# A change to a kernel

A Trainium2 kernel in Tile. Each change is traced through the code before it is run; then its result is given, and at the end why.

## The inputs

From the reference program:

~~~python
D_MODEL = 2048
BATCH = 1
SEQ = 256
DEPTH = 2
CHUNK = 64
N_META = 16
DN_ALPHA = (2 * DEPTH) ** 0.25
DN_BETA = (8 * DEPTH) ** -0.25
LN_EPS = 1e-5
RMS_EPS = 1e-6
S5_WIDTH = D_MODEL // 2
S5_GROUP = 16
S5_GROUPS = S5_WIDTH // S5_GROUP
S5_STATE = 64
MLA_HEADS = D_MODEL // 256
MLA_NOPE = 128
MLA_ROPE = 64
MLA_V = 128
MLA_Q_RANK = D_MODEL // 4
MLA_KV_RANK = D_MODEL // 8
ROPE_BASE = 10000.0
Q_BLOCK = 128
L0_IN = S5_WIDTH + MLA_Q_RANK + MLA_KV_RANK + MLA_ROPE
L0_MIX = S5_WIDTH + MLA_HEADS * MLA_V
SSD_INNER = 2 * D_MODEL
SSD_HEAD_DIM = 64
SSD_HEADS = SSD_INNER // SSD_HEAD_DIM
SSD_GROUPS = 8
SSD_HPG = SSD_HEADS // SSD_GROUPS
SSD_STATE = 128
SSD_CONV = 4
SSD_BLOCK = 128
SSD_CONV_DIM = SSD_INNER + 2 * SSD_GROUPS * SSD_STATE
L1_IN = SSD_INNER + SSD_CONV_DIM + SSD_HEADS
FFN_HIDDEN = -(-(8 * D_MODEL) // (3 * 256)) * 256
kernel_name = "hybrid_s5_mla_ssd_deepnorm_encoder"
_first_inputs = setup_inputs
_narrow_inputs = setup_inputs
~~~

The reference program's inputs, by name, type and shape:

~~~text
x: float32 [1, 256, 2048]
meta_tokens: float32 [16, 2048]
l0_w_in: float32 [2048, 1856]
l0_s5_log_dt: float32 [64]
l0_s5_a_re: float32 [64, 64]
l0_s5_a_im: float32 [64, 64]
l0_s5_b_re: float32 [64, 64, 16]
l0_s5_b_im: float32 [64, 64, 16]
l0_s5_c_re: float32 [64, 16, 64]
l0_s5_c_im: float32 [64, 16, 64]
l0_s5_d: float32 [1024]
l0_s5_w_glu: float32 [1024, 1024]
l0_mla_q_norm: float32 [512]
l0_mla_w_uq: float32 [512, 1536]
l0_mla_kv_norm: float32 [256]
l0_mla_w_ukv: float32 [256, 2048]
l0_w_out: float32 [2048, 2048]
l0_ln1_g: float32 [2048]
l0_ln1_b: float32 [2048]
l0_ffn_w_gate: float32 [2048, 5632]
l0_ffn_w_up: float32 [2048, 5632]
l0_ffn_w_down: float32 [5632, 2048]
l0_ln2_g: float32 [2048]
l0_ln2_b: float32 [2048]
l1_w_in: float32 [2048, 10304]
l1_conv_w: float32 [4, 6144]
l1_conv_b: float32 [6144]
l1_dt_bias: float32 [64]
l1_a_log: float32 [64]
l1_d: float32 [64]
l1_norm_g: float32 [4096]
l1_w_out: float32 [4096, 2048]
l1_ln1_g: float32 [2048]
l1_ln1_b: float32 [2048]
l1_ffn_w_gate: float32 [2048, 5632]
l1_ffn_w_up: float32 [2048, 5632]
l1_ffn_w_down: float32 [5632, 2048]
l1_ln2_g: float32 [2048]
l1_ln2_b: float32 [2048]
~~~

## The kernel

This version passes the check below. Parts that the changes do not touch are left out, as marked.

~~~python
import math
import numpy as np
import concourse.bass as bass
import concourse.tile as tile
from concourse import mybir
F32 = mybir.dt.float32
F32R = mybir.dt.float32r
I32 = mybir.dt.int32
AF = mybir.ActivationFunctionType
ALU = mybir.AluOpType
AX = mybir.AxisListType
PSUM = bass.MemoryType.PSUM
DRAM = bass.MemoryType.DRAM
P = 128
N = 272
NM = 16
NS = 256
D = 2048
DT = 16
KC = 8
ALPHA = 4.0 ** 0.25
LN_EPS = 1e-5
RMS_EPS = 1e-6
SCALE = 192.0 ** -0.5
NHT = 44
HH = 22
def seq_rows(ms, ks, first=0):
    s = [(m, k) for k in ks for m in ms[:first]]
    for m in ms[first:]:
        s += [(m, k) for k in ks]
    return s
KS = list(range(8, 16)) + list(range(8))
PRE = (3, 1, 1, 1, 1, 1, 2)
NPRE = sum(PRE)
def seq_pre(ms, ks):
    s, i = [], 0
    for n in PRE:
        s += [(m, k) for k in ks for m in ms[i:i + n]]
        i += n
    return s + seq_rows(ms[i:], ks)
SEQ = {
# ... lines 42 to 68 left out
VEC = {}
# ... lines 70 to 77 left out
NVEC = _c
class Trunk:
    def __init__(self, tc, A, out, dbg=None):
        self.tc, self.nc, self.A, self.out = tc, tc.nc, A, out
        self.dbg = dbg or {}
        self.uid = 0
    def dump(self, key, ap):
        if key in self.dbg:
            self.nc.sync.dma_start(self.dbg[key], ap)
    def weights(self, name):
        nc, src = self.nc, self.A["w_" + name]
        cache = {}
        def get(i):
            c = i // KC
            if c not in cache:
                cache.clear()
                st = self.wst.tile([P, KC * P], F32, tag="st", name=f"st_{name}_{c}")
# ... lines 95 to 98 left out
                hi = self.whl.tile([P, KC * P], F32R, tag="hi", name=f"hi_{name}_{c}")
                lo = self.whl.tile([P, KC * P], F32R, tag="lo", name=f"lo_{name}_{c}")
# ... lines 101 to 109 left out
    def linear(self, name, rhs, evac, n, pre=None, wide=False):
        nc = self.nc
        seq = SEQ[name]
        before = set(list(dict.fromkeys(m for m, _ in seq))[:NPRE]) if pre else set()
# ... lines 114 to 120 left out
        for i, (m, k) in enumerate(seq):
# ... lines 122 to 127 left out
            if m not in ps:
                ps[m] = self.turn[0].tile([P, 512], F32, tag="mm", name=f"mm_{name}_{m}")
# ... lines 130 to 140 left out
            if wide and nn == NS:
                nc.tensor.matmul(ps[m].rearrange("p (a b) -> p a b", a=2), lhsT=wh, rhs=x2, start=st, stop=False)
                nc.tensor.matmul(o, lhsT=wl, rhs=xh, start=False, stop=left[m] == 0)
            else:
                nc.tensor.matmul(o, lhsT=wh, rhs=xh, start=st, stop=False)
                nc.tensor.matmul(o, lhsT=wh, rhs=xl, start=False, stop=False)
                nc.tensor.matmul(o, lhsT=wl, rhs=xh, start=False, stop=left[m] == 0)
            if left[m] == 0:
                t = ps.pop(m)
# ... lines 150 to 152 left out
                if m not in before:
                    evac(m, o)
                    continue
                done.append((m, o))
                if len(done) < groups[0]:
                    continue
# ... lines 159 to 168 left out
    def merged(self, t, p, q):
        if q is None:
            return p
        self.nc.scalar.copy(t, q)
        self.nc.vector.tensor_tensor(t, t, p, op=ALU.add)
        return t
    def split(self, hi, lo, src):
        self.nc.scalar.copy(hi, src)
        self.nc.vector.tensor_tensor(lo, src, hi, op=ALU.subtract)
    @staticmethod
    def tok(n):
        return (68, 4) if n == N else (128, 2)
    def colsum(self, o, terms, ones, n):
        nc = self.nc
        tn, nt = self.tok(n)
        for i in range(nt):
            for j, t in enumerate(terms):
                last = nc.tensor.matmul(o[:, i:i + 1], lhsT=t[:, tn * i:tn * i + tn], rhs=ones[:, 0:1],
                                        start=j == 0, stop=j == len(terms) - 1)
        return last
    def spread(self, pool, ps, r, n):
        nc = self.nc
        tn, nt = self.tok(n)
        d = pool.tile([P, N], F32, tag="diag", bufs=1, name="diag")[:tn, :n]
        nc.vector.tensor_tensor(d.rearrange("p (a b) -> p a b", b=tn),
                                self.ident[:tn, :tn].unsqueeze(1).to_broadcast([tn, nt, tn]),
                                r.unsqueeze(2).to_broadcast([tn, nt, tn]), op=ALU.mult)
        o = ps.tile([P, 512], F32, tag="s", name="spread")[:, :n]
        nc.tensor.matmul(o, lhsT=self.ones[:tn, :], rhs=d, start=True, stop=True)
        return o
    def rsqrt(self, pool, v, n, act, e=None):
        nc = self.nc
        tn, nt = self.tok(n)
        r = pool.tile([P, 4], F32, tag="rs_r", bufs=2, name="rs_r")[:tn, :nt]
        t = pool.tile([P, 4], F32, tag="rs_t", bufs=2, name="rs_t")[:tn, :nt]
# ... lines 204 to 209 left out
        for _ in range(3 if e is not None else 0):
# ... lines 211 to 214 left out
        for _ in range(0 if e is not None else 1 if act else 3):
# ... lines 216 to 219 left out
    def rms(self, pool, ps, sq, w, n, e=None):
        nc = self.nc
        tn, nt = self.tok(n)
        c = ps.tile([P, 512], F32, tag="s", name="rms_c")[:tn, :nt]
        self.colsum(c, sq, self.ones, n)
        v = pool.tile([P, 4], F32, tag="rs_v", bufs=2, name="rs_v")[:tn, :nt]
        nc.vector.tensor_scalar(v, c, 1.0 / w, RMS_EPS, op0=ALU.mult, op1=ALU.add)
        return self.spread(pool, ps, self.rsqrt(pool, v, n, False, e), n)
    def vec(self, name, i):
        o, w = VEC[name]
        return self.vecs[:, o + i:o + i + 1]
    def ln_begin(self, pool, ps, xs, g=None, b=None, hx=None, late=0, tag=None):
        n = xs[0].shape[-1]
        if hx is not None:
            for j, v in ((N, g), (N + 1, b)):
                v = self.vecs[:, VEC[v][0]:VEC[v][0] + DT]
                self.split(hx[:, :, 0, j], hx[:, :, 1, j], v)
        return dict(pool=pool, ps=ps, xs=xs, n=n, g=g, b=b, hx=hx, late=late, tag=tag)
    def ln_pre(self, st, i):
        nc, x, g = self.nc, st["xs"][i], self.vec(st["g"], i)
        hi, lo = (st["hx"][:, i, c, N - st["n"]:N] for c in range(2))
        nc.scalar.activation(hi, x, AF.Identity, scale=g)
        nc.vector.scalar_tensor_tensor(lo, x, g, hi, op0=ALU.mult, op1=ALU.subtract)
    def ln_fix(self, st, t, p):
        nc, n = self.nc, st["n"]
        w = p.shape[-1] - 2
        c = self.res.tile([P, 2], F32, tag="ln_wc", bufs=4, name="ln_wc")
        nc.scalar.copy(c, p[:, w:w + 2])
        nc.vector.tensor_tensor(t[:, :w], p[:, :w], st["r"][:, n - w:n], op=ALU.mult)
        nc.vector.scalar_tensor_tensor(t[:, :w], st["nm"][:, n - w:n], c[:, 0:1], t[:, :w], op0=ALU.mult, op1=ALU.add)
        nc.scalar.activation(t[:, :w], t[:, :w], AF.Identity, bias=c[:, 1:2])
        return t[:, :w]
# ... lines 252 to 274 left out
    def ln_sums(self, st, i, x):
        nc, pool, n, xs = self.nc, st["pool"], st["n"], st["xs"]
        if i == 0:
            kp = st["ps"].tile([P, 512], F32, tag="s", name="ln_kp")[:, :n]
            nc.tensor.matmul(kp, lhsT=self.ones_first, rhs=x, start=True, stop=True)
            for key in ("k", "s1", "s2"):
                tag, bufs = st["tag"] or ("ln_" + key, 1)
                st[key] = pool.tile([P, N], F32, tag=tag, bufs=bufs, name="ln_" + key)[:, :n]
            if st["hx"] is None:
                st["m3"] = st["ps"].tile([P, 512], F32, tag="s", name="lo_m3")[0:3, :NS]
            nc.scalar.copy(st["k"], kp)
            nc.vector.tensor_tensor(x, x, st["k"], op=ALU.subtract)
            nc.scalar.activation(st["s2"], x, AF.Square)
            return
        q = pool.tile([P, N], F32, tag="ln_q", bufs=3, name="ln_q")[:, :n]
# ... lines 290 to 293 left out
        if i < DT - 2 or st["hx"] is not None:
            (nc.vector if i % 2 else nc.gpsimd).tensor_tensor(st["s1"], xs[0] if i == 1 else st["s1"], x, op=ALU.add)
            nc.gpsimd.tensor_tensor(st["s2"], st["s2"], q, op=ALU.add)
        tn, nt = self.tok(n)
        if st["hx"] is not None:
            if i == DT - 1:
                st["c"] = st["ps"].tile([P, 512], F32, tag="s", name="ln_c")[:tn, :16]
                st["mb"] = st["ps"].tile([P, 512], F32, tag="s", name="ln_mb")[:, :n]
                self.colsum(st["c"][:, 0:nt], [st["s1"]], self.ones_model, n)
                self.colsum(st["c"][:, 8:8 + nt], [st["s2"]], self.ones_model, n)
                nc.tensor.matmul(st["mb"], lhsT=self.ones_model, rhs=st["s1"], start=True, stop=True)
            return
        if i < DT - 2:
# ... lines 307 to 309 left out
        if i == DT - 2:
            st["c"] = st["ps"].tile([P, 512], F32, tag="s", name="ln_c")
        last = i == DT - 1
        o = 16 if last else 0
        c1, c2 = st["c"][:tn, o:o + nt], st["c"][:tn, o + 8:o + 8 + nt]
        a, b = ([x], [q]) if last else ([st["s1"], x], [st["s2"], q])
        self.colsum(c1, a, self.ones_model, n)
        self.colsum(c2, b, self.ones_model, n)
        for j, t in enumerate(a):
            nc.tensor.matmul(st["m3"], lhsT=self.ones_model[:, 0:3], rhs=t, start=not last and j == 0, stop=last)
        if last:
            st["b1"], st["b2"] = c1, c2
        else:
            st["a"] = pool.tile([P, 16], F32, name="ln_a")[:tn]
            nc.scalar.copy(st["a"][:, 0:nt], c1)
            nc.scalar.copy(st["a"][:, 8:8 + nt], c2)
            nc.scalar.activation(pool.tile([P, 1], F32, name="ln_pre"), st["a"][:, 8:9], AF.Sqrt)
    def ln_end(self, st):
        nc, pool, n = self.nc, st["pool"], st["n"]
        tn, nt = self.tok(n)
        sq = pool.tile([P, 4], F32, tag="rs_s", name="ln_sq")[:tn, :nt]
        v = pool.tile([P, 4], F32, tag="rs_v", bufs=2, name="ln_v")[:tn, :nt]
        if st["hx"] is None:
            mu = pool.tile([P, 4], F32, tag="rs_m", name="ln_mu")[:tn, :nt]
            nc.vector.tensor_tensor(mu, st["b1"], st["a"][:, 0:nt], op=ALU.add)
            nc.vector.tensor_tensor(sq, mu, mu, op=ALU.mult)
            nc.vector.tensor_tensor(sq, st["a"][:, 8:8 + nt], sq, op=ALU.subtract)
            nc.vector.scalar_tensor_tensor(v, st["b2"], LN_EPS, sq, op0=ALU.add, op1=ALU.add)
            st["r"] = self.rsqrt(pool, v, n, True)
            return
        nc.scalar.activation(sq, st["c"][:, 0:nt], AF.Square)
        nc.vector.scalar_tensor_tensor(v, st["c"][:, 8:8 + nt], LN_EPS, sq, op0=ALU.add, op1=ALU.subtract)
        r = self.rsqrt(pool, v, n, False)
        rb = self.spread(pool, st["ps"], r, n)
        st["r"] = self.res.tile([P, N], F32, tag="ln_r", name="ln_r")[:, :n]
        st["nm"] = self.res.tile([P, N], F32, tag="ln_nm", name="ln_nm")[:, :n]
        nc.scalar.copy(st["r"], rb)
        nc.vector.scalar_tensor_tensor(st["nm"], st["mb"], -1.0, st["r"], op0=ALU.mult, op1=ALU.mult)
    def ln_apply(self, st, i):
        nc, n, x = self.nc, st["n"], st["xs"][i]
        nc.vector.tensor_tensor(x, x, st["r"], op=ALU.mult)
        nc.vector.tensor_tensor(x, x, st["nm"], op=ALU.add)
        nc.scalar.activation(x, x, AF.Identity, bias=self.vec(st["b"], i), scale=self.vec(st["g"], i))
    def out_begin(self, pool):
        nc = self.nc
        b = pool.tile([P, D], F32, name="lo_b")
        nc.sync.dma_start(b, self.A["ln_last"][1].partition_broadcast(P))
        sel = pool.tile([3, 4], F32, name="lo_sel")
        for j, c in ((0, 1), (2, 2)):
            nc.vector.tensor_scalar(sel[:, j:j + 1], self.ident[0:3, c:c + 1], -1.0 if c == 1 else 1.0, None,
                                    op0=ALU.mult)
            nc.vector.tensor_scalar(sel[:, j + 1:j + 2], self.ident[0:3, c:c + 1], 2.0 if c == 1 else -2.0,
                                    -1.0 if c == 1 else 1.0, op0=ALU.mult, op1=ALU.add)
        g3 = pool.tile([3, D], F32R, name="lo_g")
        for q in range(4):
            f = slice(512 * q, 512 * q + 512)
            w = pool.tile([3, 512], F32, tag="lo_w", bufs=1, name="lo_w")
            wh = pool.tile([3, 512], F32R, tag="lo_wh", bufs=1, name="lo_wh")
            nc.sync.dma_start(w, self.A["ln_last"][0, f].partition_broadcast(3))
            self.parts(g3[:, f], w, wh, sel[:, 2:4])
        return dict(b=b, sel=sel, g=g3, tp=[])
    def parts(self, o, w, wh, sel):
        self.nc.scalar.activation(wh, w, AF.Identity, scale=sel[:, 1:2])
        self.nc.vector.scalar_tensor_tensor(o, w, sel[:, 0:1], wh, op0=ALU.mult, op1=ALU.add)
    def out_scale(self, st, i):
        x, e = st["xs"][i], st["ends"]
        if i == DT - 1:
            e["last"] = st["pool"].tile([P, NS], F32, name="lo_x")
            self.nc.scalar.activation(e["last"], x, AF.Identity, scale=self.vec(st["g"], i))
            return
        self.nc.scalar.activation(x, x, AF.Identity, scale=self.vec(st["g"], i))
    def out_tp(self, st, i, late=False):
        nc, e = self.nc, st["ends"]
        for j in range(8):
            q, h = j // 2, j % 2
            if j == len(e["tp"]):
                if 4 * q + 1 > i or (j > 1 and not late) or (j > 4 and i < DT - 1) or (j > 5 and i < DT):
                    return
                if 1 < j < 6:
                    tp = self.turn[0].tile([P, 512], F32, tag="mm", name="ln_tp")
                    self.turn = self.turn[1:] + self.turn[:1]
                else:
                    tp = st["ps"].tile([P, 512], F32, tag="s", name="ln_tp")
                e["tp"].append([tp, 0])
            t = e["tp"][j]
            while t[1] < 4 and 4 * q + t[1] <= i:
                k = 4 * q + t[1]
                x = e["last"] if k == DT - 1 else st["xs"][k]
                nc.tensor.matmul(t[0][:, 128 * t[1]:128 * t[1] + 128], lhsT=x[:, 128 * h:128 * h + 128],
                                 rhs=self.ident, is_transpose=True, start=t[1] == 0, stop=False)
                t[1] += 1
    def ln_out(self, st):
        nc, pool, e = self.nc, st["pool"], st["ends"]
        mu = pool.tile([3, NS], F32R, name="lo_mu")
        muh = pool.tile([3, NS], F32R, name="lo_muh")
        self.parts(mu, st["m3"], muh, e["sel"][:, 0:2])
        for j in range(8):
            q, h = j // 2, j % 2
# ... lines 408 to 410 left out
            tp = e["tp"][j][0]
            nc.tensor.matmul(tp, lhsT=mu[:, 128 * h:128 * h + 128], rhs=e["g"][:, f], start=False, stop=True)
            o = pool.tile([P, 512], F32, tag="ln_o", bufs=8, name="ln_o")
            r = st["r"][:, h:h + 1]
# ... lines 415 to 417 left out
            else:
                nc.vector.scalar_tensor_tensor(o, tp, r, e["b"][:, f], op0=ALU.mult, op1=ALU.add)
            nc.sync.dma_start(self.out[128 * h:128 * h + 128, f], o)
    def ln_split(self, st):
        for i in KS:
            self.split(st["hx"][:, i, 0, N - st["n"]:N], st["hx"][:, i, 1, N - st["n"]:N], st["xs"][i])
    def run(self):
        tc, nc, A = self.tc, self.nc, self.A
        with tc.tile_pool(name="const", bufs=1) as cp, \
                tc.tile_pool(name="res", bufs=1) as res, \
                tc.tile_pool(name="wst", bufs=4) as self.wst, \
                tc.tile_pool(name="whl", bufs=3) as self.whl, \
                tc.tile_pool(name="mm", bufs=3, space=PSUM) as self.mm, \
                tc.tile_pool(name="scr", bufs=1, space=DRAM) as self.scr:
            self.res = res
            self.vecs = cp.tile([P, NVEC], F32, name="vecs")
            self.ident = cp.tile([P, P], F32, name="ident")
            self.ones_model = cp.tile([P, P], F32, name="ones_model")
            nc.gpsimd.memset(self.ones_model, 1.0 / D)
            self.ones_first = cp.tile([P, P], F32, name="ones_first")
            nc.gpsimd.memset(self.ones_first, 1.0 / P)
            self.ones = cp.tile([P, P], F32, name="ones")
            nc.gpsimd.memset(self.ones, 1.0)
            self.halfpi = cp.tile([P, 1], F32, name="halfpi")
# ... lines 442 to 446 left out
    def operand(self, name):
        return self.res.tile([P, DT, 2, N + 2], F32R, tag="hx", name=name)
    def ffn(self, x, st, layer, n, g, b):
# ... lines 450 to 452 left out
        with tc.tile_pool(name=f"ffn{layer}", bufs=1) as pool, \
                tc.tile_pool(name=f"ffnmx{layer}", bufs=1, space=PSUM) as mx, \
                tc.tile_pool(name=f"ffnps{layer}", bufs=4, space=PSUM) as ps:
# ... lines 456 to 459 left out
            def rhs(k, m, e=0):
                return hx[:, k, :, o:N + e]
            def fix():
                return pool.tile([P, N], F32, tag="fix", bufs=4, name="fix")
            for half in range(2):
                ax = pool.tile([P, HH, 2, n], F32R, tag="ax", name=f"ax{layer}{half}")
                hold = {}
                def evac(m, p, q=None):
                    s = pool.tile([P, n], F32, tag="silu", bufs=5, name="silu")
                    if m < NHT:
                        hold[m] = s
                        behind[0] = nc.scalar.activation(s, self.merged(s, p, q), AF.Silu).ins
                        return
                    j = m - NHT
                    p = self.merged(s, p, q)
                    s = hold.pop(j)
                    behind[1] = nc.vector.tensor_tensor(s, s, p, op=ALU.mult).ins
                    self.split(ax[:, j - half * HH, 0, :], ax[:, j - half * HH, 1, :], s)
                pre = (st, fix) if half == 0 else None
                self.linear(("gu_a", "gu_b")[half] + str(layer), rhs, evac, n, pre, True)
# ... lines 480 to 489 left out
                def rhs_d(k, m):
                    return ax[:, k - half * HH, :, :]
                def evac_d(m, p, q=None):
                    if half == 0:
                        nc.vector.scalar_tensor_tensor(xs[m], xs[m], ALPHA, p, op0=ALU.mult, op1=ALU.add)
                        if q is not None:
                            nc.vector.tensor_tensor(xs[m], xs[m], q, op=ALU.add)
                    else:
                        self.ln_add(st2, m, p, q)
# ... lines 499 to 503 left out
    def layer0_mixer(self, hx):
        tc, nc, A = self.tc, self.nc, self.A
        with tc.tile_pool(name="l0", bufs=1) as pool, \
                tc.tile_pool(name="l0pa", bufs=3, space=PSUM) as pa, \
                tc.tile_pool(name="l0ps", bufs=2, space=PSUM) as ps:
            self.turn = (self.mm,)
            s5_pool = tc.tile_pool(name="s5", bufs=1)
            s5 = s5_pool.__enter__()
            def work(name):
                return pool.tile([P, N], F32, tag="w", bufs=10, name=name)
            loaded = {}
            def rhs(k, m):
                c = k // 2
                if c not in loaded:
                    if c % 4 == 0:
                        loaded["t"] = pool.tile([P, 8, N], F32, tag=f"t{c // 4 + 1}", name="xin")
                    t = loaded[c] = loaded["t"][:, 2 * (c % 4):2 * (c % 4) + 2, :]
                    for j in range(0, 2, 2 if c else 1):
                        e, f = slice(j, 2 if c else j + 1), slice(2 * c + j, 2 * c + 2 if c else j + 1)
                        (nc.sync if c else nc.scalar).dma_start(t[:, e], A["xT"][:, f, :])
                        self.split(hx[:, f, 0, :N], hx[:, f, 1, :N], t[:, e])
                return hx[:, k, :, :N]
            cos = pool.tile([P, N], F32, name="cos")
            sin = pool.tile([P, N], F32, name="sin")
            perm = pool.tile([P, P], F32, name="perm")
            ql = pool.tile([P, 4, N], F32, tag="qr", name="ql")
            kvl = pool.tile([P, 2, N], F32, name="kvl")
            kr = pool.tile([P, N], F32, name="kr")
            u = pool.tile([P, 8, N], F32, name="u")
            sq = {}
            def rope(dst, src):
                xs = work("rope_x")
                nc.scalar.copy(xs, src)
                sw = pa.tile([P, 512], F32, tag="s", name="rope_sw")[:, :N]
                nc.tensor.matmul(sw, lhsT=perm, rhs=xs, start=True, stop=True)
                t = work("rope_t")
                nc.vector.tensor_tensor(t, sw, sin, op=ALU.mult)
                nc.vector.tensor_tensor(xs, xs, cos, op=ALU.mult)
                nc.vector.tensor_tensor(dst, xs, t, op=ALU.add)
            def rms(lat, nt, g, hi, lo):
                tot = work("sq")
                nc.scalar.activation(tot, lat[:, 0, :], AF.Square)
                for i in range(1, nt):
                    q = work("sq")
                    nc.scalar.activation(q, lat[:, i, :], AF.Square)
                    nc.vector.tensor_tensor(tot, tot, q, op=ALU.add)
                r = self.rms(pool, pa, [tot], nt * P, N)
                for i in range(nt):
                    nc.vector.scalar_tensor_tensor(lat[:, i, :], lat[:, i, :], self.vec(g, i), r,
                                                   op0=ALU.mult, op1=ALU.mult)
                    self.split(hi[:, i, :], lo[:, i, :], lat[:, i, :])
            qn = pool.tile([P, 2, 4, N], F32R, tag="t2", name="qn")
            kn = pool.tile([P, 2, 2, N], F32R, name="kn")
            def evac_a(m, p):
                if m < 12:
                    nc.scalar.copy(ql[:, m - 8, :], p)
                    if m == 11:
                        rms(ql, 4, "qg", qn[:, 0], qn[:, 1])
                elif m < 14:
                    nc.scalar.copy(kvl[:, m - 12, :], p)
                    if m == 13:
                        rms(kvl, 2, "kvg", kn[:, 0], kn[:, 1])
                else:
                    rope(kr, p)
            S = S5(self, s5, ps, u)
            def evac_u(m, p):
                nc.scalar.copy(u[:, m, :], p)
                S.run(m)
            def evac_0(m, p):
                if m < 8:
                    nc.scalar.copy(u[:, m, :], p)
                else:
                    evac_a(m, p)
            self.linear("in0b", rhs, evac_0, N)
            S.load()
            for t, a in ((self.ident, "ident"), (self.vecs, "vecs"), (cos, "cos"), (sin, "sin"), (perm, "perm")):
                nc.sync.dma_start(t, A[a])
            S.setup()
            self.linear("in0a", rhs, evac_0, N)
            qk = self.res.tile([P, DT, N], F32, tag="x", name="qk")
            qr = pool.tile([P, 4, N], F32, tag="qr", name="qrope")
            def evac_q(m, p):
                if m < 8:
                    nc.scalar.copy(qk[:, m, :], p)
                else:
                    rope(qr[:, m - 8, :], p)
            self.linear("uq", lambda k, m: qn[:, :, k, :], evac_q, N)
            def evac_k(m, p):
                nc.scalar.copy(qk[:, 8 + m, :], p)
            S.run(0)
            self.linear("ukv", lambda k, m: kn[:, :, k, :], evac_k, N)
            v = pool.tile([P, 3, 1024], F32, tag="t1", name="v")
            wv = []
            for k in range(2):
                w = self.wst.tile([P, KC * P], F32, tag="st", name=f"wv{k}")
                nc.sync.dma_start(w[:, :1024], A["w_v"][k])
                wv.append(w)
            for i, (t0, tn) in enumerate(self.KT):
                for c in range(2):
                    vp = self.mm.tile([P, 512], F32, tag="mm", name="vp")
                    for k in range(2):
                        nc.tensor.matmul(vp[:tn, :], lhsT=kvl[:, k, t0:t0 + tn],
                                         rhs=wv[k][:, 512 * c:512 * c + 512], start=k == 0, stop=k == 1)
                    nc.scalar.copy(v[:tn, i, 512 * c:512 * c + 512], vp[:tn, :])
            self.dump("qk", qk)
            self.dump("qr", qr)
            self.dump("kr", kr)
            self.dump("v", v)
            S.run(1)
            probs = self.scores(pool, work, pa, 0, qk, qr, kr)
            for h in range(8):
                nxt = self.scores(pool, work, pa, h + 1, qk, qr, kr) if h < 7 else None
                last = self.values(work, pa, h, probs, v, qk[:, h, :])
                probs = nxt
                if h < 6:
                    self.linear(f"in0_{h + 2}", rhs, evac_u, N)
            s5_pool.__exit__(None, None, None)
            mx = self.operand("mix")
            for h in range(8):
                self.split(mx[:, 8 + h, 0, :N], mx[:, 8 + h, 1, :N], qk[:, h, :])
            x = self.res.tile([P, DT, N], F32, tag="x", name="x0")
            for c in range(4):
                nc.sync.dma_start(x[:, 4 * c:4 * c + 4, :], A["xT"][:, 4 * c:4 * c + 4, :])
            def mix(k, m):
                return mx[:, k, :, :N]
            def evac_b(m, p):
                nc.vector.scalar_tensor_tensor(x[:, m, :], x[:, m, :], ALPHA, p, op0=ALU.mult, op1=ALU.add)
            self.linear("out0b", mix, evac_b, N)
            gh = pool.tile([P, 4, 2, N], F32R, tag="t1", name="gh")
            gl = pool.tile([P, 4, 2, N], F32R, tag="t2", name="gl")
            gx = [(gh, gl)[i // 4][:, i % 4] for i in range(8)]
            with tc.issue_after(last.ins):
                for i in range(8):
                    nc.scalar.activation(u[:, i, :], u[:, i, :], AF.Gelu_apprx_tanh)
            for i in range(8):
                self.split(gx[i][:, 0, :], gx[i][:, 1, :], u[:, i, :])
            self.dump("g", u)
            def evac_g(m, p):
                s = work("sg")
                nc.scalar.activation(s, p, AF.Sigmoid)
                nc.vector.tensor_tensor(s, s, u[:, m, :], op=ALU.mult)
                self.split(mx[:, m, 0, :N], mx[:, m, 1, :N], s)
            self.linear("glu", lambda k, m: gx[k], evac_g, N)
            ln_pool = tc.tile_pool(name="l0ln", bufs=1)
            st = self.ln_begin(ln_pool.__enter__(), ps, [x[:, i, :] for i in range(DT)],
                               "ln00g", "ln00b", mx, 8)
            def evac_o(m, p):
                self.ln_add(st, m, p)
            self.linear("out0a", mix, evac_o, N)
            self.ln_end(st)
            ln_pool.__exit__(None, None, None)
        return x, st
    QT = ((0, 80, 80), (80, 128, 208), (208, 64, 272))
    KT = ((0, 80), (80, 128), (208, 64))
    def scores(self, pool, work, ps, h, qk, qr, kr):
        nc = self.nc
        ba = ps.tile([P, 512], F32, tag="s", name="sc_a")
        bb = ps.tile([P, 512], F32, tag="s", name="sc_b")
        where = (ba[:, 0:80], ba[:, 80:288], bb[:, 0:272])
        hp = 64 * (h % 2)
        probs = []
        for i, (q0, nq, nk) in enumerate(self.QT):
            s = where[i][:nq, :]
            nc.tensor.matmul(s, lhsT=qk[:, h, q0:q0 + nq], rhs=qk[:, 8 + h, :nk], start=True, stop=False)
            nc.tensor.matmul(s, lhsT=qr[hp:hp + 64, h // 2, q0:q0 + nq], rhs=kr[hp:hp + 64, :nk],
                             start=False, stop=True)
        for i, (q0, nq, nk) in enumerate(self.QT):
            s = where[i][:nq, :]
            if i == 0:
                nc.vector.memset(s[0:16, 16:80], -1e30)
            if i == 1:
                nc.vector.memset(s[0:64, 144:208], -1e30)
            m = pool.tile([P, 1], F32, tag=f"mx{i}", bufs=2, name="mx")[:nq, :]
            z = pool.tile([P, 1], F32, tag=f"sm{i}", bufs=2, name="sm")[:nq, :]
            p = work("prob")[:nq, :nk]
            nc.vector.tensor_reduce(m, s, axis=AX.X, op=ALU.max)
            nc.vector.tensor_scalar(m, m, -SCALE, None, op0=ALU.mult)
            nc.scalar.activation(p, s, AF.Exp, bias=m, scale=SCALE, accum_out=z)
            nc.vector.reciprocal(z, z)
            nc.vector.tensor_scalar(p, p, z, None, op0=ALU.mult)
            probs.append(p)
        return probs
    def values(self, work, ps, h, probs, v, out):
        nc = self.nc
        ta = ps.tile([P, 512], F32, tag="s", name="pt_a")
        ot = self.mm.tile([P, 512], F32, tag="mm", name="att_o")
        o = ot[:, :N]
        dst = (ta[:, 0:272], ta[:, 272:464], ot[:, 288:352])
        for i, (q0, nq, nk) in enumerate(self.QT):
            for j, (k0, kn) in enumerate(self.KT):
                if k0 < nk:
                    nc.tensor.transpose(dst[j][:kn, q0 - k0:q0 - k0 + nq], probs[i][:, k0:k0 + kn],
                                        self.ident[:nq, :nq])
        pts = []
        for j, (k0, kn) in enumerate(self.KT):
            t = work("pt")[:kn, :N - k0]
            nc.scalar.copy(t, dst[j][:kn, :])
            pts.append(t)
        for j, (k0, kn) in enumerate(self.KT):
            nc.tensor.matmul(o[:, k0:N], lhsT=v[:kn, j, 128 * h:128 * h + 128], rhs=pts[j],
                             start=j == 0, stop=j == 2)
        return nc.scalar.copy(out, o)
    def layer1_mixer(self, x, st0):
        tc, nc, A = self.tc, self.nc, self.A
        with tc.tile_pool(name="l1", bufs=1) as pool, \
                tc.tile_pool(name="l1mx", bufs=1, space=PSUM) as mx, \
                tc.tile_pool(name="l1ps", bufs=4, space=PSUM) as ps:
            self.turn = (self.mm, self.mm, mx, self.mm)
            mask = pool.tile([P, 416], F32, name="ssd_mask")
            nc.scalar.dma_start(mask, A["ssd_mask"])
            bt = pool.tile([P, 8, N], F32, name="bt")
            ct = pool.tile([P, 8, NS], F32, name="ct")
            cst = pool.tile([P, 3, 64], F32, name="cst")
            dtt = pool.tile([P, 3, 64], F32, name="dtt")
            csd = self.scr.tile([64, N], F32, name="cs_dram")
            ST = ((0, 128), (128, 128), (256, 16))
            hx = st0["hx"]
            def rhs(k, m, e=0):
                o = N - ncols(m)
                return hx[:, k, :, o:N + e]
            def ncols(m):
                return NS if m < 32 else 260 if 72 <= m < 80 else N
            def conv(m, p, dst, n):
                t = pool.tile([P, N], F32, tag="conv", bufs=3, name="conv")[:, :n]
                i = m - 32
                wo, bo = VEC["cw"][0] + 4 * i, VEC["cb"][0] + i
                w = [self.vecs[:, wo + c:wo + c + 1] for c in range(4)]
                nc.scalar.activation(t, p, AF.Identity, bias=self.vecs[:, bo:bo + 1], scale=w[3])
                for c in (1, 2, 3):
                    nc.vector.scalar_tensor_tensor(t[:, c:], p[:, :n - c], w[3 - c], t[:, c:],
                                                   op0=ALU.mult, op1=ALU.add)
                nd = dst.shape[-1]
                nc.scalar.activation(dst, t[:, n - nd:], AF.Silu)
            def evac_h(m, p):
                if m < 72:
                    conv(m, p, bt[:, m - 64, :], N)
                elif m < 80:
                    conv(m, p, ct[:, m - 72, :], 260)
                else:
                    self.steps(pool, ps, p, cst, dtt, csd, ST)
            def fix():
                return pool.tile([P, N], F32, tag="xs", bufs=8, name="fix")
# ... lines 746 to 752 left out
            def proj(g):
                def evac(m, p, q=None):
                    if m < 32:
                        z = pool.tile([P, NS], F32, tag="z", bufs=8, name="z")
                        nc.scalar.activation(z, self.merged(z, p, q), AF.Silu)
                        z_t[m] = z
                    else:
                        xs = pool.tile([P, N], F32, tag="xs", bufs=8, name="xs")
                        conv(m, p, xs, N)
                        xs_t[m - 32] = xs
                self.linear(f"in1_{g}", rhs, evac, ncols, wide=True)
            def wout(name, ks, first, final):
                def evac(m, p):
                    if first:
                        nc.vector.scalar_tensor_tensor(xl[m], xl[m], ALPHA, p, op0=ALU.mult, op1=ALU.add)
                    elif final:
                        self.ln_add(st, m, p)
                    else:
                        nc.vector.tensor_tensor(xl[m], xl[m], p, op=ALU.add)
                def yr(k, m):
                    return ys[k // 4][:, k % 4]
                self.linear(name, yr, evac, NS)
# ... lines 775 to 791 left out
    def steps(self, pool, ps, p, cst, dtt, csd, ST):
        nc = self.nc
        def tl(tag):
            return pool.tile([P, N], F32, tag="xs", bufs=8, name=tag)
# ... lines 796 to 807 left out
        dt = e
        nc.vector.scalar_tensor_tensor(dt, x, 0.0, y, op0=ALU.max, op1=ALU.add)
        a = pool.tile([P, 1], F32, name="dt_a")
        nc.scalar.activation(a, self.vec("alog", 0), AF.Exp)
# ... lines 812 to 815 left out
        nc.vector.tensor_tensor_scan(cs, one, x, 0.0, ALU.mult, ALU.add)
        nc.sync.dma_start(csd, cs[0:64, :])
        for src, dst in ((cs, cst), (dt, dtt)):
            t = ps.tile([P, 512], F32, tag="s", name="dt_t")
            for i, (s0, sn) in enumerate(ST):
                nc.tensor.transpose(t[:sn, 64 * i:64 * i + 64], src[0:64, s0:s0 + sn], self.ident[0:64, 0:64])
            nc.scalar.copy(dst[:, 0:2, :], t[:, 0:128])
            nc.scalar.copy(dst[0:16, 2, :], t[0:16, 128:192])
    def ssd(self, pool, ps, g, bt, ct, cst, dtt, csd, mask, xs_t, z_t, ST):
        nc = self.nc
        LT = ((0, 0, 256), (256, 112, 144), (400, 240, 16))
        csb = pool.tile([P, 8, NS], F32, tag="csb", name="csb")
        nc.sync.dma_start(csb, csd[8 * g:8 * g + 8, NM:N].partition_broadcast(P))
        cp = ps.tile([P, 512], F32, tag="s", name="cb_p")
        for i, (s0, sn) in enumerate(ST):
            c, l0, ln = LT[i]
            nc.tensor.matmul(cp[:sn, c:c + ln], lhsT=bt[:, g, s0:s0 + sn], rhs=ct[:, g, l0:l0 + ln],
                             start=True, stop=True)
        cb = pool.tile([P, 416], F32, tag="cb", name="cb")
        nc.vector.tensor_tensor(cb[:, 0:400], cp[:, 0:400], mask[:, 0:400], op=ALU.mult)
        nc.vector.tensor_tensor(cb[0:16, 400:416], cp[0:16, 400:416], mask[0:16, 400:416], op=ALU.mult)
        de = pool.tile([P, 8, 416], F32, tag="de", name="de")
        for r in range(8):
            h = 8 * g + r
            for i, (s0, sn) in enumerate(ST):
                c, l0, ln = LT[i]
                nc.vector.tensor_scalar(de[:sn, r, c:c + ln], csb[:sn, r, l0:l0 + ln], cst[:sn, i, h:h + 1], 0.0,
                                        op0=ALU.subtract, op1=ALU.min)
        for half in range(2):
            rs = slice(4 * half, 4 * half + 4)
# ... lines 846 to 851 left out
        xd = pool.tile([P, 3, 512], F32, tag="xd", name="xd")
        for i, (s0, sn) in enumerate(ST):
            t = ps.tile([P, 512], F32, tag="s", name="xs_p")
            for j in range(4):
                nc.tensor.transpose(t[:sn, 128 * j:128 * j + 128], xs_t[4 * g + j][:, s0:s0 + sn], self.ident)
            nc.vector.tensor_tensor(xd[:sn, i, :].rearrange("p (h d) -> p h d", d=64),
                                    t[:sn, :].rearrange("p (h d) -> p h d", d=64),
                                    dtt[:sn, i, 8 * g:8 * g + 8].unsqueeze(2).to_broadcast([sn, 8, 64]), op=ALU.mult)
        yf, tot = [], None
        for j in range(4):
            yp = ps.tile([P, 512], F32, tag="s", name="y_p")
            for i, (s0, sn) in enumerate(ST):
                c, l0, ln = LT[i]
                for e in range(2):
                    nc.tensor.matmul(yp[64 * e:64 * e + 64, l0:l0 + ln],
                                     lhsT=xd[:sn, i, 128 * j + 64 * e:128 * j + 64 * e + 64],
                                     rhs=de[:sn, 2 * j + e, c:c + ln], start=i == 0, stop=i == 2)
            y = pool.tile([P, NS], F32, tag="y", bufs=2, name="y")
# ... lines 870 to 874 left out
            if j:
                q = pool.tile([P, N], F32, tag="ln_q", bufs=3, name="yq")[:, :NS]
                nc.scalar.activation(q, y, AF.Square)
                nc.vector.tensor_tensor(tot, tot, q, op=ALU.add)
            else:
                tot = pool.tile([P, NS], F32, tag="yt", bufs=2, name="yt")
                nc.scalar.activation(tot, y, AF.Square)
            yf.append(y)
        return yf, tot
    def ssd_norm(self, pool, ps, g, f, ys):
        nc = self.nc
        yf, tot = f
        yx = ys[g] = pool.tile([P, 4, 2, NS], F32R, tag="yx", bufs=4, name="yx")
        r = self.rms(pool, ps, [tot], 512, NS, nc.gpsimd)
        for j in range(4):
            nc.vector.scalar_tensor_tensor(yf[j], yf[j], self.vec("ssd_g", 4 * g + j), r, op0=ALU.mult, op1=ALU.mult)
            self.split(yx[:, j, 0, :], yx[:, j, 1, :], yf[j])
class S5:
    def __init__(self, T, pool, ps, u):
        self.T, self.pool, self.ps, self.u = T, pool, ps, u
        self.nc = T.nc
    def t(self, name, shape, dt=F32, bufs=None, tag=None):
        return self.pool.tile([P] + shape, dt, name=name, tag=tag or name, bufs=bufs)
# ... lines 898 to 930 left out
    def zsqr(self, o, a):
        v = self.nc.vector
        t = self.t("zs", [64], tag="cm2", bufs=1).rearrange("p (r a) -> p r a", r=2)
        v.tensor_tensor(t, a, a, op=ALU.mult)
        v.scalar_tensor_tensor(o[:, 1], a[:, 0], 2.0, a[:, 1], op0=ALU.mult, op1=ALU.mult)
        v.tensor_tensor(o[:, 0], t[:, 0], t[:, 1], op=ALU.subtract)
    def expm1(self, x, name):
# ... lines 938 to 941 left out
        v.tensor_scalar(ok, x, -87.0, None, op0=ALU.is_ge)
        v.tensor_scalar(xc, x, -87.0, 88.0, op0=ALU.max, op1=ALU.min)
        v.tensor_scalar(k, xc, 1.4426950408889634, 12582912.0, op0=ALU.mult, op1=ALU.add)
        v.tensor_scalar(k, k, -12582912.0, None, op0=ALU.add)
# ... lines 946 to 957 left out
    def load(self):
        self.prm = self.t("prm", [3, 32], tag="ro0")
        self.nc.sync.dma_start(self.prm, self.T.A["s5p"])
    def setup(self):
        nc, T = self.nc, self.T
# ... lines 963 to 965 left out
        dt, _ = self.expm1(ldt, "dt")
# ... lines 967 to 976 left out
        v.scalar_tensor_tensor(r, k, -3.0199159819e-7, r, op0=ALU.mult, op1=ALU.add)
        v.tensor_scalar(r, r, -3.1415925, 3.1415925, op0=ALU.max, op1=ALU.min)
        z1 = self.t("z1", [2, 32])
        cs, sn = z1[:, 0], z1[:, 1]
# ... lines 981 to 1026 left out
        for j in range(1, 7):
            self.zsqr(wz[:, :, j], wz[:, :, j - 1])
        for (tz, lo, n) in ((ez, 0, 8), (gz, 3, 9)):
            nc.gpsimd.memset(tz[:, 0, :, 0], 1.0)
            nc.gpsimd.memset(tz[:, 1, :, 0], 0.0)
            w, j = 1, lo
            while w < n:
                m = min(w, n - w)
                self.zmul(tz[:, :, :, w:w + m], tz[:, :, :, 0:m], wz[:, :, j], [32, m])
                w, j = 2 * w, j + 1
# ... lines 1037 to 1039 left out
        with self.T.tc.issue_after(behind):
            nc.gpsimd.memset(gb, 0.0)
            for b in range(2):
# ... lines 1043 to 1045 left out
                for z in (ca, kb, m4):
                    nc.gpsimd.memset(z, 0.0)
                self.zb.append((gb, ca, kb, m4))
        self.ready = {}
        self.prep(0)
    def prep(self, q):
        nc, T = self.nc, self.T
        g = nc.gpsimd
        gb, ca, _, _ = self.zb[q % 2]
        s = slice(4 * q, 4 * q + 4)
        bc = self.t("bc", [4, 4, 16], bufs=1)
        nc.sync.dma_start(bc, T.A["s5bc"][:, s])
        cr, ci, nci = self.t("cr", [4, 16]), self.t("ci", [4, 16]), self.t("nci", [4, 16])
        fr = self.fr[:, s].unsqueeze(2).to_broadcast([P, 4, 16])
        fi = self.fi[:, s].unsqueeze(2).to_broadcast([P, 4, 16])
        self.cmul(g, cr, ci, bc[:, :, 2, :], bc[:, :, 3, :], fr, fi, [4, 16])
        nc.scalar.mul(nci, ci, -1.0)
        for (o, n, k0, xr, xi, sign) in ((gb, 4, 1, bc[:, :, 0, :], bc[:, :, 1, :], 1), (ca, 5, 0, cr, ci, -1)):
            ar = self.pr[:, s, k0:k0 + n].unsqueeze(3).to_broadcast([P, 4, n, 16])
            ai = self.pi[:, s, k0:k0 + n].unsqueeze(3).to_broadcast([P, 4, n, 16])
            xn = (nci if sign < 0 else xi).unsqueeze(2).to_broadcast([P, 4, n, 16])
            xr = xr.unsqueeze(2).to_broadcast([P, 4, n, 16])
# ... lines 1068 to 1076 left out
            for h in range(2):
                hs = slice(64 * h, 64 * h + 64)
                nc.scalar.copy(o[hs, 0, :, :, h, :], t1[hs])
                nc.scalar.copy(o[hs, 1, :, :, h, :], t3[hs])
    def prep_pe(self, q):
        nc, T = self.nc, self.T
# ... lines 1083 to 1086 left out
        for ri in range(2):
            tp = self.ps.tile([P, 512], F32, tag="s", name="gt_p")
            for t in range(4):
                nc.tensor.transpose(tp[:, 128 * t:128 * t + 128],
                                    gb[:, ri, t].rearrange("p a b c -> p (a b c)"), T.ident)
            nc.scalar.copy(gt[:, ri].rearrange("p a b -> p (a b)"), tp)
        kp = self.ps.tile([P, 512], F32, tag="s", name="kb_p")[:, :128]
        for t in range(4):
            for ri in range(2):
                nc.tensor.matmul(kp[32 * t:32 * t + 32, :], lhsT=gb[:, ri, t, 3].rearrange("p a b -> p (a b)"),
                                 rhs=ca[:, ri, t, 1:5].rearrange("p a b c -> p (a b c)"),
                                 start=ri == 0, stop=ri == 1)
        for t in range(4):
            b = slice(32 * t, 32 * t + 32)
            nc.scalar.copy(kb[b, :, b], kp[b, :].rearrange("p (a b) -> p a b", b=32))
        ec, es = self.t("ec", [4, 72], bufs=1), self.t("es", [4, 72], bufs=1)
        sh = [P, 4, 9, 8]
# ... lines 1104 to 1111 left out
    def run(self, q):
# ... lines 1113 to 1119 left out
        ud = T.scr.tile([4, 32, N], F32, name=f"u_dram{q}")
        nc.sync.dma_start(ud.rearrange("t r n -> (t r) n"), u[:, q, :])
        u2 = self.t("u2", [4, N], bufs=1)
        for k in range(4):
            nc.sync.dma_start(u2[32 * k:32 * k + 32, :, 0:N - k], ud[:, :, k:N].rearrange("t r n -> r t n"))
        w = []
        for ri in range(2):
            wp = self.ps.tile([P, 512], F32, tag="s", name="w_p")[:, :272].rearrange("p (a b) -> p a b", b=68)
            for t in range(4):
                nc.tensor.matmul(wp[:, t, :], lhsT=gt[:, ri, t, :],
                                 rhs=u2[:, t, :].rearrange("p (c k) -> p c k", k=4)[:, :, 0],
                                 start=True, stop=True)
            w.append(wp)
        c, s = ec[:, :, 0:68], es[:, :, 0:68]
        a1, a2, b1, b2 = (self.t(f"ro{i}", [4, 68]) for i in range(4))
# ... lines 1135 to 1141 left out
        def fl(t):
            return t.rearrange("p a b -> p (a b)")
# ... lines 1144 to 1152 left out
        yp = self.ps.tile([P, 512], F32, tag="s", name="s5y_p")[:, :N]
        yv = yp.rearrange("p (c k) -> p c k", k=4)
        uv = u[:, q, :].rearrange("p (c k) -> p c k", k=4)
        for d in range(4):
            nc.tensor.matmul(yv[:, :, d:4], lhsT=kb[:, 3 - d, :], rhs=uv[:, :, 0:4 - d], start=d == 0, stop=False)
        for k in range(4):
            for ri in range(2):
                for t in range(4):
                    nc.tensor.matmul(yv[32 * t:32 * t + 32, 1:68, k],
                                     lhsT=ca[:, ri, t, 3 - k].rearrange("p a b -> p (a b)"),
                                     rhs=(sr, si)[ri][:, t, 0:67], start=False, stop=k == 3 and ri == 1)
# ... lines 1164 to 1168 left out
def _tiles(w, seq):
    k, m = w.shape
    t = w.reshape(k // P, P, m // P, P).transpose(0, 2, 1, 3)
    ms = np.array([s[0] for s in seq])
    ks = np.array([s[1] for s in seq])
    t = t[ks, ms].reshape(len(seq) // KC, KC, P, P).transpose(0, 2, 1, 3)
    return np.ascontiguousarray(t).reshape(len(seq) // KC, P, KC * P)
def _cols(v):
    return v.reshape(-1, P).T
def arrays(inputs):
    I = {k: np.asarray(v) for k, v in inputs.items()}
    f32 = np.float32
    A = {}
# ... lines 1182 to 1220 left out
    def st(a):
        return a.reshape((32, 2, 64) + a.shape[2:]).transpose((1, 2, 0) + tuple(range(3, a.ndim + 1))).reshape(
            (P, 32) + a.shape[2:])
# ... lines 1224 to 1244 left out
def kernel(**inputs):
    import concourse.bacc as bacc
    from concourse.bass_utils import run_bass_kernel_spmd
    A = arrays(inputs)
    nc = bacc.Bacc("TRN2", target_bir_lowering=False, num_devices=1)
    feed, aps = {}, {}
    for name, a in A.items():
        feed["in_" + name] = a
        aps[name] = nc.dram_tensor("in_" + name, a.shape, mybir.dt.from_np(a.dtype), kind="ExternalInput").ap()
    out = nc.dram_tensor("out_0", (NS, D), F32, kind="ExternalOutput").ap()
# ... lines 1255 to 1260 left out
~~~

## The check

Each version is built for the chip and then run in the instruction-level simulator with its race detector on. The run must end, and the outputs must be finite and agree with the reference within bounds. A version can fail by a data race, a semaphore race, a deadlock, NaN or inf, wrong values, a read of memory that it has not written, or a refusal by the build. The simulator fills memory that was never written with NaN and refuses most reads of bytes that still belong to an earlier tile. Tile gives a tile its slot at its first write; tiles of one tag take their slots in the order in which the code first writes them, while other ready work may be reordered; a deadlock over slots is found when the kernel is built. The race detector takes semaphore waits and drains, with what follows from them, as order. Queue order serves between TensorE's matmuls and transposes, except in the row-tile case below; on another engine it does not order a compute instruction's write after an earlier compute instruction's read, whatever the distance. It also counts as data races, when nothing orders them, two engines on one PSUM bank and 32-partition quadrant, reads included; two matmuls from different row tiles of one tiling mode into one bank and quadrant; and two Pool instructions in which different Q7 cores both read or both write the same 16 partitions, the cores being counted from each operand's start partition. A wait on an engine's compute instruction covers its earlier compute instructions. Most reads of SBUF or PSUM bytes last written under another tensor's name are refused, padding included.

## Change 1, to the kernel above

~~~diff
--- before.py
+++ after.py
@@ -596,14 +596,17 @@
             wv = []
             for k in range(2):
                 w = self.wst.tile([P, KC * P], F32, tag="st", name=f"wv{k}")
-                nc.sync.dma_start(w[:, :1024], A["w_v"][k])
-                wv.append(w)
+                nc.sync.dma_start(w, A["w_v"][k])
+                wv.append([self.whl.tile([P, KC * P], F32R, tag=t, name=f"{t}_wv{k}") for t in ("hi", "lo")])
+                self.split(*wv[-1], w)
             for i, (t0, tn) in enumerate(self.KT):
                 for c in range(2):
                     vp = self.mm.tile([P, 512], F32, tag="mm", name="vp")
-                    for k in range(2):
-                        nc.tensor.matmul(vp[:tn, :], lhsT=kvl[:, k, t0:t0 + tn],
-                                         rhs=wv[k][:, 512 * c:512 * c + 512], start=k == 0, stop=k == 1)
+                    terms = [(a, b, k) for k in range(2) for a, b in ((0, 0), (1, 0), (0, 1))]
+                    for a, b, k in terms:
+                        nc.tensor.matmul(vp[:tn, :], lhsT=kn[:, a, k, t0:t0 + tn],
+                                         rhs=wv[k][b][:, 512 * c:512 * c + 512],
+                                         start=(a, b, k) == terms[0], stop=(a, b, k) == terms[-1])
                     nc.scalar.copy(v[:tn, i, 512 * c:512 * c + 512], vp[:tn, :])
             self.dump("qk", qk)
             self.dump("qr", qr)
@@ -653,13 +656,13 @@
             self.ln_end(st)
             ln_pool.__exit__(None, None, None)
         return x, st
-    QT = ((0, 80, 80), (80, 128, 208), (208, 64, 272))
+    QT = ((0, 16, 16), (16, 128, 144), (144, 128, 272))
     KT = ((0, 80), (80, 128), (208, 64))
     def scores(self, pool, work, ps, h, qk, qr, kr):
         nc = self.nc
         ba = ps.tile([P, 512], F32, tag="s", name="sc_a")
         bb = ps.tile([P, 512], F32, tag="s", name="sc_b")
-        where = (ba[:, 0:80], ba[:, 80:288], bb[:, 0:272])
+        where = (ba[:, 0:16], ba[:, 16:160], bb[:, 0:272])
         hp = 64 * (h % 2)
         probs = []
         for i, (q0, nq, nk) in enumerate(self.QT):
@@ -669,10 +672,8 @@
                              start=False, stop=True)
         for i, (q0, nq, nk) in enumerate(self.QT):
             s = where[i][:nq, :]
-            if i == 0:
-                nc.vector.memset(s[0:16, 16:80], -1e30)
-            if i == 1:
-                nc.vector.memset(s[0:64, 144:208], -1e30)
+            if i:
+                nc.vector.memset(s[0:64, nk - 64:nk], -1e30)
             m = pool.tile([P, 1], F32, tag=f"mx{i}", bufs=2, name="mx")[:nq, :]
             z = pool.tile([P, 1], F32, tag=f"sm{i}", bufs=2, name="sm")[:nq, :]
             p = work("prob")[:nq, :nk]
@@ -689,11 +690,13 @@
         ot = self.mm.tile([P, 512], F32, tag="mm", name="att_o")
         o = ot[:, :N]
         dst = (ta[:, 0:272], ta[:, 272:464], ot[:, 288:352])
+        nc.vector.memset(dst[1][64:128, 0:64], 0.0)
         for i, (q0, nq, nk) in enumerate(self.QT):
             for j, (k0, kn) in enumerate(self.KT):
                 if k0 < nk:
-                    nc.tensor.transpose(dst[j][:kn, q0 - k0:q0 - k0 + nq], probs[i][:, k0:k0 + kn],
-                                        self.ident[:nq, :nq])
+                    a, kn = max(k0 - q0, 0), min(kn, nk - k0)
+                    nc.tensor.transpose(dst[j][:kn, q0 + a - k0:q0 + nq - k0], probs[i][a:nq, k0:k0 + kn],
+                                        self.ident[a:nq, a:nq])
         pts = []
         for j, (k0, kn) in enumerate(self.KT):
             t = work("pt")[:kn, :N - k0]
~~~

### Trace

1. The diff, hunk by hunk.
 - Value projection: `w` is loaded whole, then split into F32R tiles from `self.whl` (tags `hi`, `lo`). The matmuls into `vp` use `kn` and three terms per `k`, where `kvl` and plain `w` were used.
 - `QT` becomes (0,16,16), (16,128,144), (144,128,272); `KT` stays (0,80), (80,128), (208,64).
 - `where`: `ba[:, 0:16]`, `ba[:, 16:160]`, `bb[:, 0:272]`.
 - Score masks: one memset of `s[0:64, nk - 64:nk]` for i = 1, 2.
 - `values`: a memset of `dst[1][64:128, 0:64]`, and transposes trimmed by `a` and by a smaller `kn`.

2. Value projection. `w` is [P, KC*P] = [128, 1024], so `w` and `w[:, :1024]` are the same bytes, and the DMA shape is unchanged. `self.split(*wv[-1], w)` writes hi by `nc.scalar.copy` and lo by a subtract, both before the first matmul. The `hi` and `lo` tags have 3 slots each; the loop takes two of each, with first writes in the order hi0, lo0, hi1, lo1. The earlier weight tiles of `ukv` have their last readers in `linear`, already issued, so the slots can be released.

3. Operand dtypes. `kn` is F32R with shape [P, 2, 2, N]; `kn[:, a, k, t0:t0 + tn]` selects part a and tile k, matching `kn[:, 0]` and `kn[:, 1]` passed as hi and lo to `rms`. Both operands are F32R. The terms are (0,0), (1,0), (0,1) for k = 0 and then k = 1, so start falls on (0,0,0) and stop on (0,1,1): six matmuls, one group, one 512-column bank. The product is hi·hi + lo·hi + hi·lo, the same three-term form as `linear`. This hunk closes.

4. Do the scores stay in bounds and masked? i = 0: 16 queries by 16 keys in `ba[:16, 0:16]`. i = 1: queries 16–143 by keys 0–143 in `ba[:, 16:160]`, width 144. i = 2: queries 144–271 by 272 keys in `bb`. The masks: for i = 1, rows 0–63 are queries 16–79, and columns 80:144 are keys 80–143, the next chunk. For i = 2, rows 0–63 are queries 144–207, and columns 208:272 are hidden from them. Chunks of 64 after 16 meta tokens fit. For i = 0 all 16 keys are visible, so no mask is needed. The memsets are fp32 on Vector, legal in PSUM, and start at partition 0. Every score byte that the reduce and the Exp read was written by the matmul pair, and the softmax tiles take the same number of `w` slots as before. Closes.

5. The transposes in `values`, all trips:
 - i = 0 (q0 0, nq 16, nk 16). j = 0: a = 0, kn = min(80, 16) = 16, so `dst[0][:16, 0:16]` from `probs[0][0:16, 0:16]`. j = 1 has 80 < 16 false; j = 2 is likewise skipped.
 - i = 1 (q0 16, nk 144). j = 0: a = 0, kn = 80, so `dst[0][:80, 16:144]`. j = 1: a = 64, kn = min(128, 64) = 64, so `dst[1][:64, 0:64]` from `probs[1][64:128, 80:144]` with `ident[64:128, 64:128]`. j = 2 is skipped.
 - i = 2 (q0 144, nk 272). j = 0: `dst[0][:80, 144:272]`. j = 1: a = 0, kn = 128, `dst[1][:128, 64:192]`. j = 2: a = 64, kn = 64, `dst[2][:64, 0:64]` from `probs[2][64:128, 208:272]`.
 The 64-row operands start at partition 64, a legal row position, and operand and identity share it.

6. Row tiles: can two of one tiling mode meet in one bank? In `ta` the contraction lengths are 16, 128, 64, 128, 128, with only one 64-row tile (at 64). In `ot` the transpose comes from row tile 64 and the last value matmul (K = 64) from row tile 0. That matmul reads `pts[2]`, which `nc.scalar.copy(t, dst[j][:kn, :])` makes from the transpose's output, so a wait stands between them. No race arises here.

7. The added memset: Vector writes `ta` partitions 64–127, columns 272:336, before the transposes into that bank; Tile orders two engines on a bank within a tensor. The transposes that follow do not write those bytes: `dst[1][:64, 0:64]` stays on partitions 0–63, and `dst[1][:128, 64:192]` starts at column 336. A transpose's start flag clears bits and leaves data, as the Trainium skill's PSUM page has it for `first_mm`. So `dst[1]` is filled over [128, 192]: columns 0:64 by transpose plus memset, columns 64:192 by i = 2. `dst[2]` is filled over [64, 64].

8. Is `dst[0]` filled over what is read? The copy loop rebinds its names: `for j, (k0, kn) in enumerate(self.KT)`, so kn is again 80 at j = 0 and the read is `dst[0][:80, :]`, columns 0:272. Step 5 lists the writers: columns 16:144 and 144:272 on all 80 partitions, but columns 0:16 only on partitions 0–15. Partitions 16–79, columns 0:16 of `ta` have no writer. The trimmed `kn` of 16 keeps the i = 0 transpose from covering them, and the sole memset lies in `dst[1]`. Before the change the i = 0 block was 80 by 80, with masked probabilities of zero there.

9. What do those bytes hold? `ta` is a tile of `pa`, tag `s`, 3 slots, reused by `rope_sw`, `rms_c`, `spread`, `sc_a` and `sc_b`; a full-width earlier tile such as `rope_sw` writes [128, 272]. The bytes therefore belong to an earlier tile, or were never written. The ScalarE copy for h = 0 reads them under the name `pt_a`; no order of instructions supplies a write. The matmul `o[:, k0:N]` with `v[:80]` would then mix them into queries 0–15.

10. Weighing. The first-hunk split, masks, row tiles and memset all close. The unfilled 64 by 16 block of `dst[0]` is certain on every schedule and met at the first head's copy to `pt`. The forecast is a refused read of bytes not written by this tile; NaN or wrong values would be only its later consequence.

Verdict before the run: it reads memory that it has not written, or goes out of bounds (chance of passing: 3 in 100).

### Result

The version read memory that it had not written, or went out of bounds.

~~~text
RuntimeError: Attempt to read data for psum tensor pt_a_1890 (id: 64) accessed memory that's potentially conflicting with
  - sc_b_1823 (line 664, 
~~~

## Trying a fix

Step 8 already found this fault. The refused tensor `pt_a_1890` is `ta`; the uncovered block is partitions 16 to 79, columns 0:16, of `dst[0]`. `sc_b_1823` owned that bank earlier, and 664 is its `bb = ps.tile` line. The message is cut after that number.

~~~diff
--- before.py
+++ after.py
@@ -691,4 +691,5 @@
         o = ot[:, :N]
         dst = (ta[:, 0:272], ta[:, 272:464], ot[:, 288:352])
+        nc.vector.memset(dst[0][:80, 0:16], 0.0)
         nc.vector.memset(dst[1][64:128, 0:64], 0.0)
         for i, (q0, nq, nk) in enumerate(self.QT):
~~~

The memset writes the missing block under the name `pt_a`, from partition 0, and the first transpose then replaces its top 16 rows. The zeros are the masked probabilities for queries 0 to 15. No tile or slot is added, and Tile orders Vector before TensorE on the bank. `dst[1]` and `dst[2]` are already filled. What remains is a hidden fault in the value projection, in the trimmed transposes at row 64, or in how the start flag treats memset bytes. Chance of passing: 88 in 100.

The patched version passed the check.

The pass confirms the missing zeros and that the memset bytes survive the transposes' start flags in the check; it was not run on a chip. The patch cures the fault, giving the block a real writer. It keeps all of change 1 and costs one more Vector instruction in `values`. The printed code shows no second place with this gap. The value projection hunk was tested only together with the rest, so it is not proven alone.

## Why change 1 failed

The rule is the check's: most reads of bytes that still belong to an earlier tile are refused, the ScalarE copy's here among them. Before the change the first transpose was 80 by 80, and its masked columns carried probabilities of zero into these bytes. A chip would be harmed (not run): by the code, what the bank held before, `sc_b` scores in the reported case, would be multiplied by `v` rows 16 to 79 into queries 0 to 15.

The trace in hindsight. Step 8 decided it, by listing every writer of `dst[0]` against the 80-partition copy. The result settles step 9's doubt between an earlier tile's bytes and never-written ones: they belonged to `sc_b`. Step 10's "first head's copy" is not named in the message; that it was head 0 is likely. Step 2 leaned on the left-out lines of `linear` for the release of the `hi` and `lo` slots. Step 7's reading, that a start flag leaves the memset data in place, is what the patched version relies on for `dst[1]`, and it passed.

To carry over. When a change trims the blocks that fill a tile piece by piece, in PSUM or SBUF, list the rectangles still written and compare their union with each later read, especially where a second loop rebinds the untrimmed extent.
